# Depthwise convolution of the conformer mixer: part of one channel tile's taps moved from the tensor engine to the vector engine, with a rebalanced PSUM evacuation

A Trainium2 kernel in raw Bass, reviewed for correctness before it was run.

## The reference

~~~python
import jax, jax.numpy as jnp
from jax import lax
import numpy as np
D_MODEL = 1024
BATCH = 1
SEQ = 512
DEPTH = 4
CHUNK = 64
N_MIXERS = 3
CONV_A_WIDTH = 31
CONV_C_WIDTH = 3
SGU_BLOCK = 128
SGU_HEADS = 8
SGU_WIDTH = 2 * D_MODEL
SGU_GROUP = SGU_WIDTH // SGU_HEADS
D_FF = -(-8 * D_MODEL // (3 * 256)) * 256
D_PLE = 256
ALPHA = (2 * DEPTH) ** 0.25
BETA = (8 * DEPTH) ** -0.25
LN_EPS = 1e-5
N_A = (DEPTH + 2) // 3
N_B = (DEPTH + 1) // 3
N_C = DEPTH // 3
kernel_name = "interleaved_conv_sgu_shortconv_deepnorm_trunk"
def layer_norm(x, g, b):
    xf = x.astype(jnp.float32)
    mu = jnp.mean(xf, axis=-1, keepdims=True)
    xc = xf - mu
    var = jnp.mean(xc * xc, axis=-1, keepdims=True)
    y = xc * lax.rsqrt(var + LN_EPS) * g.astype(jnp.float32) + b.astype(jnp.float32)
    return y.astype(x.dtype)
def rms_norm(x, g):
    xf = x.astype(jnp.float32)
    y = xf * lax.rsqrt(jnp.mean(xf * xf, axis=-1, keepdims=True) + LN_EPS) * g.astype(jnp.float32)
    return y.astype(x.dtype)
def causal_depthwise_conv(x, w):
    k, c = w.shape
    return lax.conv_general_dilated(
        x, w[:, None, :].astype(x.dtype), window_strides=(1,), padding=[(k - 1, 0)],
        dimension_numbers=("NWC", "WIO", "NWC"), feature_group_count=c)
def mixer_conformer_conv(x, w_pw1, b_pw1, w_dw, b_dw, ln_g, ln_b, w_pw2):
    h = x @ w_pw1 + b_pw1
    a, g = jnp.split(h, 2, axis=-1)
    h = a * jax.nn.sigmoid(g)
    h = causal_depthwise_conv(h, w_dw) + b_dw
    h = jax.nn.silu(layer_norm(h, ln_g, ln_b))
    return h @ w_pw2
def mixer_sgu(x, w_in, b_in, ln_g, ln_b, w_s, b_s, w_out):
    bsz, seq, _ = x.shape
    z = jax.nn.gelu(x @ w_in + b_in)
    u, v = jnp.split(z, 2, axis=-1)
    v = layer_norm(v, ln_g, ln_b)
    v = v.reshape(bsz, seq // SGU_BLOCK, SGU_BLOCK, SGU_HEADS, SGU_GROUP)
    pos = jnp.arange(SGU_BLOCK) // CHUNK
    mask = pos[:, None] >= pos[None, :]
    w_m = jnp.where(mask[None], w_s, jnp.zeros_like(w_s))
    f = jnp.einsum("hts,bnshg->bnthg", w_m, v) + jnp.transpose(b_s)[None, None, :, :, None]
    return (u * f.reshape(bsz, seq, SGU_WIDTH)) @ w_out
def mixer_short_conv(x, w_in, w_conv, w_out):
    bg, cg, h = jnp.split(x @ w_in, 3, axis=-1)
    y = causal_depthwise_conv(cg * h, w_conv)
    return (bg * y) @ w_out
def swiglu(x, w_gate, w_up, w_down):
    return (jax.nn.silu(x @ w_gate) * (x @ w_up)) @ w_down
def setup_inputs(seed: int = 0) -> dict:
    key = jax.random.key(seed)
    ks = jax.random.split(key, 32)
    f32 = jnp.float32
    def nrm(k, shape, scale):
        return jax.random.normal(k, shape, f32) * scale
    D, E = D_MODEL, SGU_WIDTH
    return {
        "x": nrm(ks[0], (BATCH, SEQ, D), 1.0),
        "p": nrm(ks[1], (DEPTH, BATCH, SEQ, D_PLE), 1.0),
        "a_w_pw1": nrm(ks[2], (N_A, D, 2 * D), D ** -0.5),
        "a_b_pw1": nrm(ks[3], (N_A, 2 * D), 0.02),
        "a_w_dw": nrm(ks[4], (N_A, CONV_A_WIDTH, D), CONV_A_WIDTH ** -0.5),
        "a_b_dw": nrm(ks[5], (N_A, D), 0.02),
        "a_ln_g": 1.0 + nrm(ks[6], (N_A, D), 0.02),
        "a_ln_b": nrm(ks[7], (N_A, D), 0.02),
        "a_w_pw2": nrm(ks[8], (N_A, D, D), BETA * D ** -0.5),
        "b_w_in": nrm(ks[9], (N_B, D, 2 * E), D ** -0.5),
        "b_b_in": nrm(ks[10], (N_B, 2 * E), 0.02),
        "b_ln_g": 1.0 + nrm(ks[11], (N_B, E), 0.02),
        "b_ln_b": nrm(ks[12], (N_B, E), 0.02),
        "b_w_s": nrm(ks[13], (N_B, SGU_HEADS, SGU_BLOCK, SGU_BLOCK), SGU_BLOCK ** -0.5),
        "b_b_s": 1.0 + nrm(ks[14], (N_B, SGU_HEADS, SGU_BLOCK), 0.02),
        "b_w_out": nrm(ks[15], (N_B, E, D), BETA * E ** -0.5),
        "c_w_in": nrm(ks[16], (N_C, D, 3 * D), D ** -0.5),
        "c_w_conv": nrm(ks[17], (N_C, CONV_C_WIDTH, D), CONV_C_WIDTH ** -0.5),
        "c_w_out": nrm(ks[18], (N_C, D, D), BETA * D ** -0.5),
        "ln1_g": 1.0 + nrm(ks[19], (DEPTH, D), 0.02),
        "ln1_b": nrm(ks[20], (DEPTH, D), 0.02),
        "ln2_g": 1.0 + nrm(ks[21], (DEPTH, D), 0.02),
        "ln2_b": nrm(ks[22], (DEPTH, D), 0.02),
        "ffn_w_gate": nrm(ks[23], (DEPTH, D, D_FF), D ** -0.5),
        "ffn_w_up": nrm(ks[24], (DEPTH, D, D_FF), D ** -0.5),
        "ffn_w_down": nrm(ks[25], (DEPTH, D_FF, D), BETA * D_FF ** -0.5),
        "ple_w_gate": nrm(ks[26], (DEPTH, D, D), D ** -0.5),
        "ple_w_proj": nrm(ks[27], (DEPTH, D_PLE, D), D_PLE ** -0.5),
        "ple_norm_g": 1.0 + nrm(ks[28], (DEPTH, D), 0.02),
    }
def reference(x, p,
              a_w_pw1, a_b_pw1, a_w_dw, a_b_dw, a_ln_g, a_ln_b, a_w_pw2,
              b_w_in, b_b_in, b_ln_g, b_ln_b, b_w_s, b_b_s, b_w_out,
              c_w_in, c_w_conv, c_w_out,
              ln1_g, ln1_b, ln2_g, ln2_b,
              ffn_w_gate, ffn_w_up, ffn_w_down,
              ple_w_gate, ple_w_proj, ple_norm_g):
    for i in range(DEPTH):
        m, j = i % N_MIXERS, i // N_MIXERS
        if m == 0:
            h = mixer_conformer_conv(x, a_w_pw1[j], a_b_pw1[j], a_w_dw[j], a_b_dw[j],
                                     a_ln_g[j], a_ln_b[j], a_w_pw2[j])
        elif m == 1:
            h = mixer_sgu(x, b_w_in[j], b_b_in[j], b_ln_g[j], b_ln_b[j],
                          b_w_s[j], b_b_s[j], b_w_out[j])
        else:
            h = mixer_short_conv(x, c_w_in[j], c_w_conv[j], c_w_out[j])
        x = layer_norm(ALPHA * x + h, ln1_g[i], ln1_b[i])
        x = layer_norm(ALPHA * x + swiglu(x, ffn_w_gate[i], ffn_w_up[i], ffn_w_down[i]),
                       ln2_g[i], ln2_b[i])
        gate = jax.nn.sigmoid(x @ ple_w_gate[i])
        x = x + gate * rms_norm(p[i] @ ple_w_proj[i], ple_norm_g[i])
    return x
_drawn_inputs = setup_inputs
def setup_inputs(seed=0):
    import zlib
    import numpy as np
    out = dict(_drawn_inputs(seed))
    spreads = {}
    factors = {'a_b_pw1': 8.0,
     'a_b_dw': 8.0,
     'a_ln_g': 54.896,
     'a_ln_b': 55.532,
     'b_b_in': 8.0,
     'b_ln_g': 64.0,
     'b_ln_b': 64.0,
     'b_b_s': 64.0,
     'ple_norm_g': 3.228,
     'ln1_g': 3.374,
     'ln1_b': 3.429,
     'ln2_g': 3.327,
     'ln2_b': 3.459}
    for name, (base, spread) in spreads.items():
        noise = np.random.default_rng([zlib.crc32(name.encode()), seed]).standard_normal(out[name].shape)
        drawn = base * np.exp(spread * noise) if base else spread * noise
        out[name] = __import__('jax').numpy.asarray(drawn.astype(out[name].dtype))
    for name, factor in factors.items():
        out[name] = (out[name] * factor).astype(out[name].dtype)
    return out
~~~

## The kernel before

This version passed the check below.

Parts that the change does not touch are left out, as marked.

~~~python
from contextlib import ExitStack
import concourse.bass as bass
from concourse import mybir
ALU = mybir.AluOpType
ACT = mybir.ActivationFunctionType
F32 = mybir.dt.float32
F32R = mybir.dt.float32r
P = 128
BANK = 512
D_MODEL = 1024
SEQ = 512
DEPTH = 4
CHUNK = 64
X_PIECES = ((0, 1), (1, 1), (2, 2), (4, 2), (6, 2))
TAPS_A = 31
TAPS_C = 3
PHASES = 4
ROWS = P // PHASES
STEPS = TAPS_A + PHASES - 1
BLOCKS = TAPS_A + 2 * (PHASES - 1)
QUADS = (2, 3, 4, 5, 6, 7)
A_BLOCKS = 5
PAIR_ROWS = P // 2
PAIR_STEPS = TAPS_A + 1
SEGMENT = P
SEGMENTS = ((0, None), (1, None), (2, None), (3, None), (4, None), (5, 0), (5, 1))
WHOLE = 5
CENTRE_IN, CENTRE_AT = 3, 14
STATS_AT = 12
A_SHIFT = 16
LAST = len(SEGMENTS) - 1
Z_READY = 3 + len(SEGMENTS) - 2
SQ_READY = len(SEGMENTS) - 1
SGU_BLOCK = 128
SGU_HEADS = 8
SGU_WIDTH = 2 * D_MODEL
D_FF = 2816
D_PLE = 256
ALPHA = (2 * DEPTH) ** 0.25
EPS = 1e-5
DT = D_MODEL // P
FT = D_FF // P
ET = SGU_WIDTH // P
TT = SEQ // P
PAD = TAPS_A - 1
UK = 2
RING = 6
TILES = 4
LEAD = 4
HALF = SEQ // 2
SKEW = 4
AHEAD = RING - SKEW
PLAIN = 2
PAIRS = D_FF // P - 2 * PLAIN
PAIR_UNITS = 2
SPLIT_AT = 2 * PLAIN
WORK = 3
# ... lines 58 to 72 left out
def plan():
    stages, freed = [], {}
    at = {"unit": 0, "g": 0, "mark": 0, "x": DT, "gate": 0, "prod": 0, "halves": 0, "apply": 0, "whole": 0, "pair": 0}
    def stage(kind, layer, k_tiles, n_groups, source=DT, skip=None, first=0):
        s = Stage(kind, layer, k_tiles)
        s.src0 = at["x"] - source
# ... lines 79 to 155 left out
ROW_LIST = [("ln1_g", DEPTH), ("ln1_b", DEPTH), ("ln2_g", DEPTH), ("ln2_b", DEPTH), ("ple_norm_g", DEPTH),
# ... lines 157 to 159 left out
N_ROWS = 0
# ... lines 161 to 163 left out
ROW_TILES = -(-N_ROWS // P)
N_ROW_DMAS = sum((ROW0[_name] + _n * DT - 1) // P - ROW0[_name] // P + 1 for _name, _n in ROW_LIST)
def trunk(nc, ins, out):
# ... lines 167 to 171 left out
    with ctx:
# ... lines 173 to 207 left out
        psum = ctx.enter_context(nc.psum_tensor("psum", [P, 8 * BANK], F32))
# ... lines 209 to 211 left out
        lo_u = [w_lo[:, r * UK * BANK:(r + 1) * UK * BANK] for r in range(RING)]
        def tiles(t, m, n=1, width=SEQ):
            return t[:, m * width:(m + n) * width]
        def tile3(t, m, n, width=SEQ):
            return tiles(t, m, n, width).rearrange("p (n s) -> p n s", n=n)
        def many(ap, n):
            return ap.rearrange("p (o w) -> p o w", o=1).broadcast_to([P, n, ap.shape[1]])
        def bank(g, j, n=1):
# ... lines 220 to 247 left out
        def normed_pair(s, q, h):
            t, m = normed_tile(s, 2 * q)
            return tile3h(t, m, 2, h)
        def col(name, vec, m=0):
            c = ROW0[name] + vec * DT + m
            return prm[:, c:c + 1]
        HL = FT
        CONV_AT = 8 * SEQ
        CW = PAD + SEQ + 2
        conv_x = h_f32[:, CONV_AT:CONV_AT + DT * CW].rearrange("p (m s) -> p m s", m=DT)
        CONV_Y = HL + 8
        PROJ, PROJ_SQ = DT, 0
        V_BIAS, ROW_SUM, B_S, W_T, W_S = HL + 10, HL + 14, HL + 16, HL + 18, HL + 20
# ... lines 261 to 266 left out
        SPLIT_LOW = CONV_AT + DT * CW
        BLOCK_WORDS = BLOCKS * ROWS
# ... lines 269 to 274 left out
        SPLIT_HIGH = (CONV_Y + DT) * SEQ
# ... lines 276 to 285 left out
        def rows(ap, r):
            return ap[r * ROWS:(r + 1) * ROWS]
        def segment_bank(s, i, r):
            return bank(s.taps_g + i % 2, r)[:, 0:SEGMENT]
        def moves(s, i, high):
# ... lines 291 to 293 left out
            return [(y[r * size:(r + 1) * size, n_q - 1 - j, at:at + SEGMENT],
                     segment_bank(s, i, r)[j * size:(j + 1) * size])
                    for r in range(n_q // 2 * high, n_q // 2 * (high + 1)) for j in range(n_q)]
        def moved(s, i):
            return len(SEGMENTS) * (s.layer // 3) + i + 1
        def mean_bank(s):
            return bank(s.taps_g, 0, 2).rearrange("p (h s) -> p h s", h=2)[:, :, SEQ // PHASES:SEQ // PHASES + HALF]
        def square(m):
            return tiles(h_f32, m - TILES)
        def prm_taps(s):
            c = ROW0["a_w_dw"] + s.layer // 3 * TAPS_A * DT
            return prm[:, c:c + TAPS_A * DT]
        SUM_HI, SUM_LO = SPLIT_AT + 2, SPLIT_AT + 2 + 2 * TILES
# ... lines 307 to 327 left out
        MIX_FIRST = TILES
        MIX_SPLITS = (2 * TILES - 1, 3 * TILES - 1)
# ... lines 330 to 337 left out
        OUT_PARTS = ((0, 4), (4, 2), (6, 2))
# ... lines 339 to 372 left out
        def sem(name):
            return ctx.enter_context(nc.semaphore(name))
# ... lines 375 to 472 left out
        class Steps:
            def __init__(self, eng, s):
                self.eng, self.s, self.n = eng, s, 0
            def add(self, ins_):
                ins_.then_inc(self.s, 1)
                self.n += 1
            def settle(self, back=0):
                if self.n > back:
                    self.eng.wait_ge(self.s, self.n - back)
        def w_src(stage):
            L, k = stage.layer, stage.kind
# ... lines 484 to 505 left out
        def _(sp):
# ... lines 507 to 551 left out
            for s in stages:
                for grp in s.groups:
                    for ku in range(grp.units):
# ... lines 555 to 572 left out
                        if s.kind == "ple_gate" and s.layer == 0 and grp.index == 1 and ku == 1:
                            sp.wait_ge(pe_done, s.groups[0].mark)
                            sp.dma_start(tiles(h_f32, V_BIAS, 4), ins["b_b_in"][0:1, SGU_WIDTH:2 * SGU_WIDTH]
                                         .broadcast_to([P, SGU_WIDTH])).then_inc(sgu_landed, 16)
                            sp.dma_start(tiles(h_f32, B_S, 2), ins["b_b_s"].rearrange("a h t -> a (h t)")
                                         .broadcast_to([P, SGU_HEADS * SGU_BLOCK])).then_inc(sgu_landed, 16)
                            sp.dma_start(tiles(h_f32, W_S, 2).rearrange("p (h s) -> p h s", h=SGU_HEADS),
                                         ins["b_w_s"][0].rearrange("h t s -> t h s")).then_inc(sgu_landed, 16)
# ... lines 581 to 586 left out
        def _(pool):
# ... lines 588 to 590 left out
            pool.affine_select(out=ident[:, :], in_=ident[:, :], compare_op=ALU.not_equal, fill=1.0,
                               base=0, pattern=[[-1, P]], channel_multiplier=1).then_inc(const_ready, 1)
            pool.memset(rep[:, :], 0.0).then_inc(const_ready, 1)
            pool.wait_ge(const_ready, 4)
# ... lines 595 to 607 left out
        def _(pe):
# ... lines 609 to 625 left out
            def take_half(g):
                if g >= 2:
                    name, count = freed[g - 2]
                    pe.wait_ge(by_name[name], count)
                elif g == 1:
                    pe.wait_ge(prm_ready, 2)
# ... lines 632 to 636 left out
            def unit_by_k(s, grp, ku, waits, last=None, between=None):
                slot, by_token = (grp.unit + ku) % RING, s.kind == "sgu_v"
                first = grp.unit == 0
                for a in range(UK):
# ... lines 641 to 660 left out
                    for j in range(TILES):
# ... lines 662 to 664 left out
                        done = pe.matmul(bank(grp.g, j), st_hi, mv_hi, start=False, stop=(ku == last and a == UK - 1),
                                         skip_group_check=by_tiles(grp))
                    if a == 0 and between is not None:
                        between()
                done.then_inc(pe_done, 1)
# ... lines 670 to 695 left out
            def centre(s):
                pe.wait_ge(moved_low, moved(s, CENTRE_IN - 1))
                pe.wait_ge(ysum_ready, s.layer // 3 + 1)
                for h in range(2):
                    last = pe.matmul(mean_bank(s)[:, h], ones_r[:, :], hcol(ysum, h), start=True, stop=True)
                last.then_inc(centre_done, 1)
            def conv_stats(s, h):
                pe.wait_ge(moved_high, moved(s, LAST - 1 + h))
                pe.wait_ge(conv_sums, 4 * (s.layer // 3) + 2 * h + 1)
                pe.matmul(hcol(half_bank(s, h, 0), h), ones[:, :], hcol(tiles(tmp, 5), h), start=True, stop=True)\
                    .then_inc(half_stats, 1)
                pe.wait_ge(conv_sums, 4 * (s.layer // 3) + 2 * h + 2)
                pe.matmul(hcol(half_bank(s, h, 1), h), ones[:, :], hcol(tiles(tmp, 4), h), start=True, stop=True)\
                    .then_inc(half_stats, 1)
            def quad_tap(s, i, e):
                n = SEGMENTS[i][0]
                for r in range(PHASES):
                    moving = rows(conv_phases(n), r)[:, e % PHASES, e // PHASES:e // PHASES + SEGMENT]
                    block = rows(tap_blocks(n), r)[:, e * ROWS:e * ROWS + P]
                    last = pe.matmul(segment_bank(s, i, r), block, moving, start=(e == 0), stop=(e == STEPS - 1))
                return last
            def pair_tap(s, i, e):
                n, at = SEGMENTS[i][0], e // 2 + SEGMENT * SEGMENTS[i][1]
                for r in range(2):
                    own = slice(r * PAIR_ROWS, (r + 1) * PAIR_ROWS)
                    last = pe.matmul(segment_bank(s, i, r), tap_blocks(n)[own, e * PAIR_ROWS:e * PAIR_ROWS + P],
                                     conv_phases(n)[own, e % 2, at:at + SEGMENT], start=(e == 0), stop=(e == PAIR_STEPS - 1))
                return last
            def conv_taps(s):
                c = s.layer // 3
                pe.wait_ge(pe_done, s.groups[-1].end())
                for i, (n, h) in enumerate(SEGMENTS):
                    if i < 2:
                        take_half(s.taps_g + i)
                    else:
                        pe.wait_ge(moved_high, moved(s, i - 2))
                        pe.wait_ge(moved_low, moved(s, i - 2))
                    if i == CENTRE_IN + 1:
                        pe.wait_ge(centre_saved, c + 1)
                    pe.wait_ge(conv_phased, len(QUADS) * c + n + 1)
                    pe.wait_ge(blocks_made, len(QUADS) * c + n + 1)
                    for e in range(STEPS if h is None else PAIR_STEPS):
                        last = quad_tap(s, i, e) if h is None else pair_tap(s, i, e)
                        if i == CENTRE_IN and e == CENTRE_AT:
                            centre(s)
                        if i == LAST and e == STATS_AT:
                            conv_stats(s, 0)
                    last.then_inc(taps_done, 1)
            def centre_half(s, h):
                pe.wait_ge(y_ready, 2 * s.norm + h + 1)
                if s.kind == "ffn_out" and h == 0:
                    pe.wait_ge(proj_freed, 2 * s.layer + 2)
                pe.matmul(hcol(centre_bank(s, h), 0), ones_r[:, :], hcol(ysum, h),
                          start=True, stop=True).then_inc(y_centred, 1)
            def stats_half(s, h):
                sum_z, sum_sq = hcol(half_bank(s, h, 0), 0), hcol(half_bank(s, h, 1), 0)
                if h == 0:
                    if s.groups[-1].whole is not None:
                        pe.wait_ge(z_whole, 2 * s.groups[-1].whole + 2)
                    pe.wait_ge(half_sums, 3 * s.norm + 1)
# ... lines 756 to 774 left out
            def starts(grp, k, j, h):
                first = k == (UK * (grp.units - SKEW) if grp.whole is not None else 0)
                return first and (h == 0 if by_tiles(grp) else j % 2 == 0)
            def half_by_k(s, grp, ku, h, normed=None, between=None):
                slot = (grp.unit + ku) % RING
                for a in range(UK):
                    k = ku * UK + a
                    hi, lo = source(s, k)
                    if normed is not None:
                        pe.wait_ge(half_hi, DT * (2 * normed.apply + h) + k + 1)
                    for j in range(TILES):
                        half_term(grp, slot, a, j, h, lo_u, hi, start=starts(grp, k, j, h))
                        half_term(grp, slot, a, j, h, hi_u, hi)
                    if normed is not None:
                        pe.wait_ge(half_lo, TILES * (2 * normed.apply + h) + k // 2 + 1)
                    for j in range(TILES):
                        done = half_term(grp, slot, a, j, h, hi_u, lo)
                    if a == 0 and between is not None:
                        between()
                return done
# ... lines 795 to 925 left out
            def embed(s):
                name, count = freed[s.groups[0].g - 1]
                pe.wait_ge(by_name[name], count)
                pe.wait_ge(p_landed, 16 * (s.layer + 1))
                for k in range(2):
# ... lines 931 to 1005 left out
        def _(act):
# ... lines 1007 to 1056 left out
            def conv_by_phase(s, n):
                act.wait_ge(prod_ready, s.prod0 + QUADS[n] // 2 + 1)
                act.copy(conv_phases(n), by_phase(conv_x[:, QUADS[n], :], n_phases(n))).then_inc(conv_phased, 1)
            def move(s, i, high):
                act.wait_ge(taps_done, moved(s, i))
                for y, out_of in moves(s, i, high):
                    last = act.copy(y, out_of)
                last.then_inc(moved_high if high else moved_low, 1)
            def save_centre(s):
                act.wait_ge(centre_done, s.layer // 3 + 1)
# ... lines 1067 to 1142 left out
            def conv_norm(s):
# ... lines 1144 to 1157 left out
                for q in range(TILES):
                    half_affine_pair(s, 1, q)
            def hi_of(ready, count, out, tile):
                act.wait_ge(ready, count)
                act.copy(out, tile).then_inc(x_hi_ready, 1)
            def plain_gate(s, grp):
                act.wait_ge(pe_done, grp.tile(1))
# ... lines 1165 to 1210 left out
            def epilogue(s, grp):
                g = grp.g
                if s.kind == "conv_in":
                    for i in range(2):
                        act.wait_ge(pe_done, grp.tile(2 + i))
                        ins_ = act.activation(tiles(tmp, 2 * (g % 2) + i), bank(g, 2 + i), ACT.Sigmoid,
                                              bias=col("a_b_pw1", 2 * (s.layer // 3) + 1, 2 * grp.index + i))
                        own.add(ins_) if i == 0 else ins_.then_inc(gate_ready, 1)
                    if grp.index == 3:
                        act.wait_ge(pe_done, s.groups[-1].end())
                        conv_by_phase(s, 4)
                        conv_by_phase(s, 5)
                        split_more(AHEAD)
                        for i in range(2):
                            move(s, i, 1)
                            move(s, i, 0)
                        move(s, 2, 0)
                        save_centre(s)
                        conv_squares(s)
                        act.wait_ge(moved_high, moved(s, 2))
                        move(s, 3, 1)
                        conv_square(s, 4)
                        move(s, 4, 1)
                        act.wait_ge(moved_low, moved(s, 3))
                        move(s, 4, 0)
                        conv_square(s, 5)
                        conv_square(s, 6)
                        conv_norm(s)
                if s.kind == "short_in":
                    act.wait_ge(pe_done, grp.tile(1))
                    act.copy(tiles(tmp, 2 * (g % 2), 2), bank(g, 0, 2)).then_inc(gate_ready, 1)
                if s.kind == "short_gate":
                    act.wait_ge(prod_ready, s.prod0 + grp.index + 1)
                    for m in range(TILES * grp.index, TILES * (grp.index + 1)):
                        act.copy(tiles(a_hi, m), tiles(h_f32, CONV_Y + m)).then_inc(x_hi_ready, 1)
                if s.kind == "sgu_u":
                    for j in range(TILES):
                        f = TILES * grp.index + j
                        act.wait_ge(pe_done, grp.tile(j))
                        ins_ = act.activation(tiles(h_f32, u_tile(f)[0]), bank(g, j), ACT.Gelu_apprx_tanh,
                                              bias=col("b_b_in", f // DT, f % DT))
                        own.add(ins_) if j < TILES - 1 else ins_.then_inc(gelu_u, 1)
                    if grp.index in (1, 3):
# ... lines 1254 to 1264 left out
                if s.kind == "ple_gate":
                    if grp.index == 1:
                        act.wait_ge(upd_ready, DT * s.layer + TILES)
                    if s is stages[-1] and grp.index == 1:
                        act.wait_ge(out_t_done, 1)
                        act.copy(out_sb(*OUT_PARTS[0]), out_psum(*OUT_PARTS[0])).then_inc(out_copied, 1)
                    for j in range(TILES if s is stages[-1] and grp.index == 1 else 0):
                        act.wait_ge(pe_done, grp.tile(j))
                        act.activation(tiles(tmp, j), bank(g, j), ACT.Sigmoid).then_inc(gate_ready, 1)
                    for h in range(0 if s is stages[-1] and grp.index == 1 else 2):
                        act.wait_ge(pe_done, grp.tile(2 * h + 1))
# ... lines 1276 to 1286 left out
            def mixer_out(s):
                first, last = s.groups
                if s.layer % 3 == 0:
                    split_to(last.unit + AHEAD)
# ... lines 1291 to 1357 left out
        def _(dve):
            own = Steps(dve, dve_step)
            def lo_of(ready, count, out_lo, x, out_hi):
                dve.wait_ge(ready, count)
                dve.tensor_tensor(out_lo, x, out_hi.bitcast(F32), ALU.subtract).then_inc(x_ready, 1)
            lo_end = [0]
# ... lines 1364 to 1400 left out
            def pair_outputs(s, p):
                grp, work = s.groups[p], pair_work(p)
                halves = bank(grp.g, 0, TILES)
                def up_first():
                    dve.wait_ge(pe_done, grp.end())
                    dve.wait_ge(pair_first, PAIRS * s.layer + p + 1)
                    own.add(dve.tensor_tensor(every_other(work, 0), many(piece(work, 1), 2), blocks2(piece(halves, 2, 2)), ALU.add))
                def up_second():
                    own.settle()
                    own.add(dve.tensor_tensor(every_other(work, 1), many(piece(work, 2), 2), blocks2(piece(halves, 5, 2)), ALU.add))
                def up_last():
                    own.settle()
                    own.add(dve.tensor_tensor(piece(work, 1), piece(work, 1), piece(halves, 1), ALU.add))
                def gate():
                    dve.tensor_tensor(blocks2(piece(work, 2, 2)), many(piece(work, 3), 2), blocks2(piece(halves, 4, 2)), ALU.add)\
                       .then_inc(pair_out, 1)
                return up_first, up_second, up_last, gate
            def pair_product(s, p):
                work = pair_work(p)
                own.settle()
                dve.wait_ge(pair_gate, PAIRS * s.layer + p + 1)
                dve.tensor_tensor(tiles(h_f32, HL + SPLIT_AT + p), tiles(work, 0), tiles(work, 1), ALU.mult).then_inc(pair_prod, 1)
            def first_weight_lo(a, ready, done):
                dve.wait_ge(ready, 1)
# ... lines 1425 to 1438 left out
                    dve.wait_ge(xf_ready, i + 1)
                    lo_of(x_hi_ready, i + 1, tiles(h_lo, i), tiles(xf, i), tiles(h_hi, i))
            lo_to(RING)
            dve.wait_ge(prm_ready, 2)
            def three(ap, n):
                return ap.rearrange("p (n s) -> p n s", n=n)
            def wait_moved(s, i):
                dve.wait_ge(moved_high, moved(s, i))
                dve.wait_ge(moved_low, moved(s, i))
            def conv_bias(s, m):
                return col("a_b_dw", s.layer // 3, m)
            def conv_tile(m, n=1):
                return tiles(h_f32, CONV_Y + m, n)
            def move(s, i, high):
                dve.wait_ge(taps_done, moved(s, i))
                for y, out_of in moves(s, i, high):
                    last = dve.tensor_copy(y, out_of)
                last.then_inc(moved_high if high else moved_low, 1)
            def centre_sum(s):
                own.settle()
                wait_moved(s, 0)
                wait_moved(s, 1)
                for m in range(2):
                    own.add(dve.scalar_tensor_tensor(tiles(tmp, 4 + m), conv_tile(2 + m), conv_bias(s, 2 + m), conv_tile(m),
                                                     ALU.add, ALU.add))
                own.settle()
                dve.tensor_tensor(ysum[:, :], tiles(tmp, 4), tiles(tmp, 5), ALU.add).then_inc(ysum_ready, 1)
            def make_blocks(s, n):
                edge, pattern = (PHASES - 1, rep[:, :]) if n < A_BLOCKS else (1, rep_pair)
                width = pattern.shape[1]
                blocks = tap_blocks(n).rearrange("p (k s) -> p k s", s=width)
                taps = prm_taps(s).rearrange("p (k m) -> p k m", m=DT)[:, :, QUADS[n]:QUADS[n] + 1]
                dve.wait_ge(const_ready, 7 + PHASES)
                own.add(dve.memset(blocks[:, 0:edge], 0.0))
                own.add(dve.memset(blocks[:, TAPS_A + edge:TAPS_A + 2 * edge], 0.0))
                dve.tensor_tensor(blocks[:, edge:edge + TAPS_A], many(pattern, TAPS_A),
                                  taps.broadcast_to([P, TAPS_A, width]), ALU.mult).then_inc(blocks_made, 1)
            def place_centred(s, m, h=None):
                part = (lambda ap: ap) if h is None else (lambda ap: hcol(ap, h))
                y = part(conv_tile(m))
                dve.scalar_tensor_tensor(y, y, conv_bias(s, m), part(mean[:, :]), ALU.add, ALU.subtract).then_inc(z_ready, 1)
            def conv_sums_of(s):
                c = s.layer // 3
                z0 = Z_READY * c
                sum_sq, sum_z, both = tiles(tmp, 4), tiles(tmp, 5), tiles(tmp, 4, 2)
                move(s, 2, 1)
                dve.wait_ge(centre_saved, c + 1)
                dve.tensor_tensor(three(conv_tile(0, 2), 2), three(conv_tile(0, 2), 2), many(mean[:, :], 2), ALU.subtract)\
                   .then_inc(z_ready, 1)
                place_centred(s, 2)
                place_centred(s, 3)
                wait_moved(s, 2)
                place_centred(s, 4)
                move(s, 3, 0)
                dve.wait_ge(z_ready, z0 + 3)
                own.add(dve.tensor_tensor(both, conv_tile(0, 2), conv_tile(2, 2), ALU.add))
                own.settle()
                own.add(dve.tensor_tensor(sum_z, sum_sq, sum_z, ALU.add))
                wait_moved(s, 3)
                place_centred(s, 5)
                dve.wait_ge(sq_ready, SQ_READY * c + 1)
                own.add(dve.tensor_tensor(tiles(tmp, 0, 2), tiles(tmp, 0, 2), tiles(tmp, 2, 2), ALU.add))
                dve.wait_ge(z_ready, z0 + 4)
                own.settle(back=1)
                own.add(dve.tensor_tensor(sum_z, sum_z, conv_tile(4), ALU.add))
                own.settle(back=1)
                own.add(dve.tensor_tensor(sum_sq, tiles(tmp, 0), tiles(tmp, 1), ALU.add))
                dve.wait_ge(z_ready, z0 + 5)
                own.settle(back=1)
                own.add(dve.tensor_tensor(sum_z, sum_z, conv_tile(5), ALU.add))
                dve.wait_ge(sq_ready, SQ_READY * c + 2)
                own.settle(back=1)
                own.add(dve.tensor_tensor(sum_sq, sum_sq, square(4), ALU.add))
                wait_moved(s, 4)
                place_centred(s, 6)
                dve.wait_ge(sq_ready, SQ_READY * c + 3)
                own.settle()
                own.add(dve.tensor_tensor(sum_sq, sum_sq, square(5), ALU.add))
                dve.wait_ge(z_ready, z0 + 6)
                own.add(dve.tensor_tensor(sum_z, sum_z, conv_tile(6), ALU.add))
                dve.wait_ge(sq_ready, SQ_READY * c + 4)
                own.settle(back=1)
                own.add(dve.tensor_tensor(sum_sq, sum_sq, square(6), ALU.add))
            def move_half(s, i):
                move(s, i, 0)
                wait_moved(s, i)
                place_centred(s, QUADS[SEGMENTS[i][0]], SEGMENTS[i][1])
            def add_half(s, i):
                c, m, h = s.layer // 3, QUADS[SEGMENTS[i][0]], SEGMENTS[i][1]
                dve.wait_ge(z_ready, Z_READY * c + i + 2)
                own.settle()
                ins_ = dve.tensor_tensor(hcol(tiles(tmp, 5), h), hcol(tiles(tmp, 5), h), hcol(conv_tile(m), h), ALU.add)
                ins_.then_inc(conv_sums, 1)
            def add_half_square(s, i):
                c, m, h = s.layer // 3, QUADS[SEGMENTS[i][0]], SEGMENTS[i][1]
                dve.wait_ge(sq_ready, SQ_READY * c + i)
                own.settle()
# ... lines 1536 to 1559 left out
            def enter_half(s, grp, h):
                for q in range(2):
                    if h == 0:
                        dve.wait_ge(enter_done, TILES * (s.layer // 3) + 2 * q + 2)
                    else:
                        dve.wait_ge(pe_done, grp.tile(2 * q + 1))
                    z = tile3h(xf, 2 * q, 2, h)
                    own.add(dve.scalar_tensor_tensor(z, z, ALPHA, pair_bank(grp.g, q, h), ALU.mult, ALU.add))
                own.settle()
                own.add(dve.tensor_tensor(tile3h(tmp, 4, 2, h), tile3h(xf, 0, 2, h), tile3h(xf, 2, 2, h), ALU.add))
# ... lines 1570 to 1572 left out
            def last_enter(s, grp):
                for q in range(2):
                    dve.wait_ge(pe_done, grp.tile(2 * q + 1))
# ... lines 1576 to 1583 left out
            def half_centre(s, h):
                dve.wait_ge(centre_kept, 2 * s.norm + h + 1)
                z = tile3h(xf, 0, 4, h)
                dve.tensor_tensor(z, z, many(hcol(mean, h), 4), ALU.subtract).then_inc(z_centred, 1)
                z = tile3h(xf, 4, 4, h)
                own.add(dve.scalar_tensor_tensor(z, z, ALPHA, many(hcol(mean, h), 4), ALU.mult, ALU.subtract))
# ... lines 1590 to 1600 left out
            def half_evict(s, grp, h):
                own.settle()
                for q in range(2):
                    if h == 0:
                        dve.wait_ge(half_done, TILES * s.norm + 2 * q + 2)
                    else:
                        dve.wait_ge(pe_done, grp.tile(2 * q + 1))
# ... lines 1608 to 1640 left out
            def half_scale(s, h, q):
# ... lines 1642 to 1644 left out
                z = normed_pair(s, q, h)
                dve.tensor_tensor(z, z, many(hcol(rstd, h), 2), ALU.mult).then_inc(half_norm, 1)
            def half_lo_pair(s, h, q):
                dve.wait_ge(half_affine, DT * (2 * s.apply + h) + 2 * q + 2)
# ... lines 1649 to 1770 left out
            def proj_out(s, i):
                dve.wait_ge(pe_done, s.groups[i].end())
                dve.tensor_copy(tiles(a_f32, PROJ + TILES * i, 4), bank(s.groups[i].g, 0, 4)).then_inc(proj_freed, 1)
            def convolve(s, m0, w_name, w0, first, end, taps, bias, fresh=True, lo_end_at=0):
                for k in range(first, end):
                    if k > first and (k - first) % 3 == 0:
# ... lines 1777 to 1813 left out
            def plain_product(s, grp):
                gate, m = tiles(tmp, 2 * (grp.g % 2), 2), HL + 2 * grp.index
                dve.wait_ge(pe_done, grp.tile(3))
# ... lines 1817 to 1820 left out
                else:
                    dve.tensor_tensor(tiles(h_f32, m, 2), bank(grp.g, 2, 2), gate, ALU.mult).then_inc(prod_ready, 1)
            def hidden_lo(ready, count, ku):
                dve.wait_ge(ready, count)
                dve.tensor_tensor(tiles(h_lo, 2 * ku, 2), tiles(h_f32, HL + 2 * ku, 2), tiles(h_hi, 2 * ku, 2).bitcast(F32),
                                  ALU.subtract).then_inc(hidden_ready, 1)
# ... lines 1827 to 1861 left out
            def epilogue(s, grp):
                g = grp.g
                if s.kind in ("conv_in", "short_in") and grp.index == 0:
                    dve.wait_ge(pe_done, grp.mark + 1)
                    own.add(dve.memset(conv_x[:, :, 0:PAD], 0.0))
                    own.add(dve.memset(conv_x[:, :, PAD + SEQ:CW], 0.0))
                if s.kind == "short_in":
                    m0 = 2 * grp.index
                    dve.wait_ge(gate_ready, s.gate0 + grp.index + 1)
                    dve.wait_ge(pe_done, grp.end())
                    dve.tensor_tensor(conv_x[:, m0:m0 + 2, PAD:PAD + SEQ], banks3(g, 2, 2),
                                      three(tiles(tmp, 2 * (g % 2), 2), 2), ALU.mult).then_inc(prod_ready, 1)
                    dve.wait_ge(prod_ready, s.prod0 + grp.index + 1)
                    own.settle()
                    convolve(s, m0, "c_w_conv", 0, 0, TAPS_C, TAPS_C, None)
                if s.kind == "conv_in":
                    w = ("a_w_dw", s.layer // 3 * TAPS_A)
                    if grp.index == 0:
                        gated_input(s, s.groups[0])
                        own.settle()
                        ahead = s.groups[3].unit + s.groups[3].units + LEAD
                        convolve(s, 0, *w, 0, 10, TAPS_A, "a_b_dw", lo_end_at=ahead)
                        make_blocks(s, 0)
                        make_blocks(s, 1)
                        gated_input(s, s.groups[1])
                        convolve(s, 0, *w, 10, 21, TAPS_A, "a_b_dw", fresh=False, lo_end_at=ahead)
                    if grp.index == 2:
                        gated_input(s, s.groups[2])
                        ahead = s.groups[3].unit + s.groups[3].units + LEAD
                        lo_more()
                        convolve(s, 0, *w, 21, 24, TAPS_A, "a_b_dw", fresh=False, lo_end_at=ahead)
                        make_blocks(s, 2)
                        lo_more()
                        convolve(s, 0, *w, 24, TAPS_A, TAPS_A, "a_b_dw", fresh=False, lo_end_at=ahead)
                        make_blocks(s, 3)
                        gated_input(s, s.groups[3])
                        make_blocks(s, 4)
                        make_blocks(s, 5)
                        lo_to(ahead)
                        lo_more(AHEAD)
                        centre_sum(s)
                    if grp.index == 3:
                        conv_sums_of(s)
                        conv_norm(s)
                if s.kind == "short_gate":
                    own.settle()
                    y4 = tiles(h_f32, CONV_Y + TILES * grp.index, 4)
                    dve.wait_ge(pe_done, grp.end())
                    dve.tensor_tensor(y4, y4, bank(g, 0, 4), ALU.mult).then_inc(prod_ready, 1)
                    for m in range(TILES * grp.index, TILES * (grp.index + 1)):
                        lo_of(x_hi_ready, s.out0 + m + 1, tiles(a_lo, m), tiles(h_f32, CONV_Y + m), tiles(a_hi, m))
                if s.kind == "sgu_v":
                    q = grp.index
                    vq = v[:, :, q * BANK:(q + 1) * BANK]
                    if q == 0:
                        dve.wait_ge(sgu_landed, 48)
                        dve.wait_ge(rowsum_done, 1)
                        dve.tensor_scalar(tiles(h_f32, ROW_SUM, 2), bank(s.table_g, 2, 2), float(D_MODEL), None,
                                          ALU.mult).then_inc(rowsum_saved, 1)
                        dve.wait_ge(rowsum_saved, 1)
                    dve.wait_ge(pe_done, grp.end())
                    dve.tensor_tensor(vq, banks3(g, 0, 4), many(tiles(h_f32, V_BIAS + q), 4), ALU.add)\
                       .then_inc(vsum_ready, 1)
                    dve.wait_ge(gelu_v, q + 1)
# ... lines 1926 to 1933 left out
                if s.kind == "ple_gate":
                    by_tile = s is stages[-1] and grp.index == 1
                    for j in range(TILES + 1):
                        m = TILES * grp.index + j
                        if j < TILES:
                            dve.wait_ge(gate_ready, s.gate0 + 2 * grp.index + (j if by_tile else j // 2) + 1)
                            own.add(dve.scalar_tensor_tensor(tiles(tmp, j), tiles(a_f32, PROJ + m),
                                                             col("ple_norm_g", s.layer, m), tiles(tmp, j),
                                                             ALU.mult, ALU.mult))
                            own.settle()
                            dve.tensor_tensor(tiles(xf, m), tiles(xf, m), tiles(tmp, j), ALU.add).then_inc(upd_ready, 1)
                        if j >= 1 and s.layer < DEPTH - 1:
                            lo_of(x_hi_ready, s.out0 + m, tiles(h_lo, m - 1), tiles(xf, m - 1), tiles(h_hi, m - 1))
            def sgu_norm():
# ... lines 1948 to 1959 left out
                for t in range(TT):
                    dve.tensor_scalar(v[:, t, :], v[:, t, :], small[:, 108 + t:109 + t], small[:, 112 + t:113 + t],
                                      ALU.mult, ALU.add).then_inc(v_ready, 1)
                for f in range(ET):
                    head = f * P // (SGU_WIDTH // SGU_HEADS)
# ... lines 1965 to 1969 left out
            def turn_mix(s):
# ... lines 1971 to 1974 left out
                dve.memset(later, 0.0).then_inc(ws_t_ready, 1)
            def sgu_gate(s, first, end):
                own.settle()
                def gated_lo(f):
                    _, low, m = u_tile(f)
                    lo_of(x_hi_ready, s.out0 + f + 1, tiles(low, m), tiles(tmp, 4 + f % 2), uf_hi(f))
                for f in range(first, end + 1):
# ... lines 1982 to 1984 left out
                    if f < end:
# ... lines 1986 to 1994 left out
                        own.settle()
                        dve.tensor_tensor(uf, uf, tiles(h_f32, u_tile(f)[0]), ALU.mult).then_inc(uf_ready, 1)
                        dve.wait_ge(uf_ready, f + 1)
                    if f > first and f - 1 not in MIX_SPLITS:
# ... lines 1999 to 2020 left out
_INS = ["x", "p", "a_w_pw1", "a_b_pw1", "a_w_dw", "a_b_dw", "a_ln_g", "a_ln_b", "a_w_pw2",
# ... lines 2022 to 2024 left out
def kernel(**inputs):
# ... lines 2026 to 2030 left out
    for name in _INS:
        a = _np.ascontiguousarray(inputs[name])
        arrays[f"in_{name}_dram"] = a
        ins[name] = nc.dram_tensor(f"in_{name}_dram", a.shape, mybir.dt.from_np(a.dtype), kind="ExternalInput").ap()
    out = nc.dram_tensor("out_0_dram", (1, SEQ, D_MODEL), F32, kind="ExternalOutput").ap()
# ... lines 2036 to 2039 left out
~~~

## The change

The 31-tap depthwise convolution runs channel tiles 2 to 7 on the tensor engine as block-Toeplitz matmuls. This change takes the first `VECTOR_TAPS = 12` taps of tile 2 off that path: the vector engine computes them into two alternating partial sums in `tmp`. It adds the partial sums to the tile once the shortened matmul chain has been moved out of PSUM. The low half of segment 4's evacuation also goes from ScalarE to VectorE, so that ScalarE can reach its squares sooner.

~~~diff
--- before.py
+++ after.py
@@ -22,8 +22,9 @@
 A_BLOCKS = 5
 PAIR_ROWS = P // 2
 PAIR_STEPS = TAPS_A + 1
 SEGMENT = P
+VECTOR_TAPS = 12
 SEGMENTS = ((0, None), (1, None), (2, None), (3, None), (4, None), (5, 0), (5, 1))
 WHOLE = 5
 CENTRE_IN, CENTRE_AT = 3, 14
 STATS_AT = 12
@@ -711,9 +712,9 @@
                 n = SEGMENTS[i][0]
                 for r in range(PHASES):
                     moving = rows(conv_phases(n), r)[:, e % PHASES, e // PHASES:e // PHASES + SEGMENT]
                     block = rows(tap_blocks(n), r)[:, e * ROWS:e * ROWS + P]
-                    last = pe.matmul(segment_bank(s, i, r), block, moving, start=(e == 0), stop=(e == STEPS - 1))
+                    last = pe.matmul(segment_bank(s, i, r), block, moving, start=(e == (VECTOR_TAPS if n == 0 else 0)), stop=(e == STEPS - 1))
                 return last
             def pair_tap(s, i, e):
                 n, at = SEGMENTS[i][0], e // 2 + SEGMENT * SEGMENTS[i][1]
                 for r in range(2):
@@ -733,9 +734,9 @@
                     if i == CENTRE_IN + 1:
                         pe.wait_ge(centre_saved, c + 1)
                     pe.wait_ge(conv_phased, len(QUADS) * c + n + 1)
                     pe.wait_ge(blocks_made, len(QUADS) * c + n + 1)
-                    for e in range(STEPS if h is None else PAIR_STEPS):
+                    for e in range(VECTOR_TAPS if n == 0 else 0, STEPS if h is None else PAIR_STEPS):
                         last = quad_tap(s, i, e) if h is None else pair_tap(s, i, e)
                         if i == CENTRE_IN and e == CENTRE_AT:
                             centre(s)
                         if i == LAST and e == STATS_AT:
@@ -1230,10 +1231,8 @@
                         act.wait_ge(moved_high, moved(s, 2))
                         move(s, 3, 1)
                         conv_square(s, 4)
                         move(s, 4, 1)
-                        act.wait_ge(moved_low, moved(s, 3))
-                        move(s, 4, 0)
                         conv_square(s, 5)
                         conv_square(s, 6)
                         conv_norm(s)
                 if s.kind == "short_in":
@@ -1453,11 +1452,22 @@
                 dve.wait_ge(taps_done, moved(s, i))
                 for y, out_of in moves(s, i, high):
                     last = dve.tensor_copy(y, out_of)
                 last.then_inc(moved_high if high else moved_low, 1)
+            def first_taps(s, m):
+                for k in range(VECTOR_TAPS):
+                    own.settle(back=1)
+                    x, w, y = conv_x[:, m, k:k + SEQ], col("a_w_dw", s.layer // 3 * TAPS_A + k, m), tiles(tmp, 4 + k % 2)
+                    if k < 2:
+                        own.add(dve.tensor_scalar(y, x, w, None, ALU.mult))
+                    else:
+                        own.add(dve.scalar_tensor_tensor(y, x, w, y, ALU.mult, ALU.add))
             def centre_sum(s):
                 own.settle()
                 wait_moved(s, 0)
+                for i in range(2):
+                    own.add(dve.tensor_tensor(conv_tile(QUADS[0]), conv_tile(QUADS[0]), tiles(tmp, 4 + i), ALU.add))
+                    own.settle()
                 wait_moved(s, 1)
                 for m in range(2):
                     own.add(dve.scalar_tensor_tensor(tiles(tmp, 4 + m), conv_tile(2 + m), conv_bias(s, 2 + m), conv_tile(m),
                                                      ALU.add, ALU.add))
@@ -1466,14 +1476,16 @@
             def make_blocks(s, n):
                 edge, pattern = (PHASES - 1, rep[:, :]) if n < A_BLOCKS else (1, rep_pair)
                 width = pattern.shape[1]
                 blocks = tap_blocks(n).rearrange("p (k s) -> p k s", s=width)
-                taps = prm_taps(s).rearrange("p (k m) -> p k m", m=DT)[:, :, QUADS[n]:QUADS[n] + 1]
                 dve.wait_ge(const_ready, 7 + PHASES)
-                own.add(dve.memset(blocks[:, 0:edge], 0.0))
+                first = VECTOR_TAPS if n == 0 else 0
+                own.add(dve.memset(blocks[:, first:first + edge], 0.0))
                 own.add(dve.memset(blocks[:, TAPS_A + edge:TAPS_A + 2 * edge], 0.0))
-                dve.tensor_tensor(blocks[:, edge:edge + TAPS_A], many(pattern, TAPS_A),
-                                  taps.broadcast_to([P, TAPS_A, width]), ALU.mult).then_inc(blocks_made, 1)
+                count = TAPS_A - first
+                taps = prm_taps(s).rearrange("p (k m) -> p k m", m=DT)[:, first:TAPS_A, QUADS[n]:QUADS[n] + 1]
+                dve.tensor_tensor(blocks[:, edge + first:edge + TAPS_A], many(pattern, count),
+                                  taps.broadcast_to([P, count, width]), ALU.mult).then_inc(blocks_made, 1)
             def place_centred(s, m, h=None):
                 part = (lambda ap: ap) if h is None else (lambda ap: hcol(ap, h))
                 y = part(conv_tile(m))
                 dve.scalar_tensor_tensor(y, y, conv_bias(s, m), part(mean[:, :]), ALU.add, ALU.subtract).then_inc(z_ready, 1)
@@ -1508,8 +1520,9 @@
                 own.add(dve.tensor_tensor(sum_z, sum_z, conv_tile(5), ALU.add))
                 dve.wait_ge(sq_ready, SQ_READY * c + 2)
                 own.settle(back=1)
                 own.add(dve.tensor_tensor(sum_sq, sum_sq, square(4), ALU.add))
+                move(s, 4, 0)
                 wait_moved(s, 4)
                 place_centred(s, 6)
                 dve.wait_ge(sq_ready, SQ_READY * c + 3)
                 own.settle()
@@ -1898,8 +1911,9 @@
                         make_blocks(s, 4)
                         make_blocks(s, 5)
                         lo_to(ahead)
                         lo_more(AHEAD)
+                        first_taps(s, QUADS[0])
                         centre_sum(s)
                     if grp.index == 3:
                         conv_sums_of(s)
                         conv_norm(s)
~~~

## The check

The check is the build for the chip, then a run in the instruction-level simulator with its race detector on. The run must end, and the outputs must be finite and agree with the reference within bounds. The ways it can end:

A. it passes
B. a data race: two accesses to the same memory (SBUF, PSUM or DRAM) that nothing orders, a PSUM bank conflict among them
C. a semaphore race: a wait that different increments can meet, or an increment or clear that is not ordered with a wait and can change what the wait sees
D. deadlock or hang: instructions wait on each other for ever, whether the build finds the cycle, the simulator stops, or the run times out
E. NaN or inf turns up in an output or on the way
F. wrong values: finite, but they differ from the reference by more than the check allows
G. a read of memory that was never written or still holds another tile's data, or an access out of bounds
H. the build refuses the kernel: no space, an operand or instruction that the hardware rules do not allow, or a check of the builder such as low-precision accumulation
I. the chip stops the program with an error

## The review, before the run

**Tap split (values).** `quad_tap` makes column group j from block `e + j`, and block b holds tap b − 3. Tap 12 is first needed at e = 12, j = 3, which is block 15. At e = 12 the column groups j = 0, 1, 2 read blocks 12, 13, 14, which would be taps 9, 10, 11 and must be zero.
- `blocks[:, first:first + edge]` clears exactly blocks 12 to 14.
- `blocks[:, edge + first:edge + TAPS_A]` fills 15 to 33 with taps 12 to 30, 19 on both sides.
- Blocks 34 to 36 are cleared as before. The last step, e = 33, reads columns 1056 to 1183 of 1184.
- Blocks 0 to 11 stay unwritten, and nothing reads them.
- `start` moved to e = 12 together with the loop range. Segments with n ≠ 0 keep 0.

The vector side covers k = 0 to 11 with `conv_x[:, m, k:k + SEQ]`, causal because PAD is 30. The weight column is `c * 31 + k`, the same layout as `prm_taps`. Every tap is counted once, in full fp32.

**First-tap chain.** k = 0 and 1 initialise tmp 4 and 5. From k = 2, each step reads the tile written two steps earlier. `own.settle(back=1)` leaves only the immediately preceding step outstanding, so that write has landed. `centre_sum` opens with a full `own.settle()`, and each in-place add into `conv_tile(QUADS[0])` is followed by another. tmp 4 and 5 are therefore read before the loop over m overwrites them.

**conv_x tile 2.** `gated_input(s, s.groups[1])` writes it on the same engine, long before. The steps settled since then are later VectorE instructions, so it has landed. The padding memsets are also settled. ScalarE only reads it, in `conv_by_phase`. The squares of tiles 4 to 7 go to `h_f32` tiles 0 to 3, below `CONV_AT`.

**tmp 4 and 5, earlier users.** These are now written before `wait_moved`, which makes this the least trusted place because some placement code is not shown. The sigmoids use only tmp 0 to 3. Tensor-engine readers from earlier stages precede the conv_in matmuls that VectorE has waited for. ScalarE readers precede the gate that `gated_input` consumes. The 37-block tap buffer (1184 words) does not fit in these two tiles (1024 words). The visible bases `SPLIT_LOW` and `SPLIT_HIGH` point into `h_f32`.

**conv_tile(2).** ScalarE writes both halves. `wait_moved(s, 0)` covers both semaphores before the in-place add. `ysum`, `place_centred(s, 2)` and the squares come after, so the mean and the variance include the added taps.

**moved_low.** Per layer the increments are ScalarE for segments 0, 1, 2 and VectorE for 3, 4, 5, 6, seven as before. VectorE passes `wait_moved(s, 2)` before `move(s, 3, 0)` and `wait_moved(s, 3)` before `move(s, 4, 0)`, so the order is fixed. The removed ScalarE wait served only the move that left with it. `moved_high` is unchanged.

**PSUM.** Segment 4 lies in `taps_g`. VectorE reads banks 0 and 1 while ScalarE reads 2 and 3 and segment 5 is written in two of the other four banks. The Trainium skill's PSUM page makes simultaneous engine access to one bank and quadrant an error; the banks here differ. Segment 6 reuses `taps_g` only after both `moved(s, 4)` waits. The mean columns in banks 0 and 1 were read before `centre_saved`, which the tensor engine awaits before segment 4.

**Deadlock.** VectorE's `move(s, 4, 0)` follows its wait for `sq_ready` 2. ScalarE gives that in `conv_square(s, 4)`, ahead of its own `move(s, 4, 1)`. Besides its `conv_phased` and `blocks_made`, which are given before any move, segment 4 needs only `moved(s, 2)` and `centre_saved`. Segment 3's `centre` needs `ysum_ready`, which needs segments 0 and 1 only. `first_taps` waits on no other engine. There is no cycle.

**Build.** `tensor_scalar` with a [P, 1] pointer and `scalar_tensor_tensor` are used in forms that already exist. Their operands start at partition 0, and the shapes agree.

Chances: A 89, B 4, C 1, D 1, E 0.5, F 2, G 1, H 1, I 0.5.

Forecast: A

## The result

The version passed the check. It also gave the right result on a Trainium2 chip.

## Which parts matter

Each of these was run through the same check:

- the change without its part at lines 715 to 737 (from `last = pe.matmul(segment_bank(s, i, r), block, moving, start=(e == 0),`) of the kernel before: read memory that it had not written, or went out of bounds ("RuntimeError: Attempt to read data for sbuf tensor a_f32_59 (id: 16) accessed memory that's potentially conflicting with /   - a_hi_55 (line 178, ")
- the change without its part at lines 1234 to 1235 (from `act.wait_ge(moved_low, moved(s, 3))`) of the kernel before: failed with a data race ("PsumBankConflict: PSUM bank conflict (core 0): Activation READ(psum) and the earlier DVE READ(psum) both use PSUM bank 0, partitions 0-31, and nothing orders them: the earlier instruction is DVE instruction #175 and engine Activation is only synchronized with DVE instructions through #166. Two engines may not access one 2048-byte PSUM bank within the same 32-partition quadrant at the same time, reads included and whether or not their bytes overlap (here partitions 0-31 on DVE and 0-31 on Activation): the bank is one single-ported RAM per partition and th")
- the change without its part at lines 1470 to 1475 (from `taps = prm_taps(s).rearrange("p (k m) -> p k m", m=DT)[:, :, QUADS[n]:`) of the kernel before: gave wrong values ("output 0 (1, 512, 1024): relative error 1.977e-01 (under 2e-2 is asked for); farthest at (0, 478, 593): -6.147249221801758 for -0.24834585189819336")

## Why

The passing run and the three runs with a part left out show that three edits are needed: which blocks are built, which must agree with which steps the tensor engine runs, and who moves segment 4.

**Step range against built blocks.** `STEPS` is 34, so segment 0 now runs e = 12 to 33, which is 22 steps. `quad_tap` reads blocks e to e + 3 through `tap_blocks(n)`, so the lowest block read is 12 and the highest is 36. `make_blocks` for n = 0 clears blocks 12 to 14, fills 15 to 33 and clears 34 to 36. Blocks 0 to 11 are left as they are.

With the old range and old `start` put back, the simulator stopped on a read of `a_f32_59` "potentially conflicting with" `a_hi_55`. That agrees with steps from e = 0 reading blocks this layer no longer writes, in memory that last held another tensor. The placement lines are left out, so the link to those exact bytes is inferred. Moving only the range and keeping `start=(e == 0)` would have left the chain without a matmul that has `start` set; that was not run.

**The three zero blocks.** Block b holds tap b − 3. From e = 12, column group j = 0 reads blocks 12, 13 and 14; j = 1 reads 13 and 14 of them; j = 2 reads 14. With the old `make_blocks`, those blocks hold taps 9, 10 and 11, which `first_taps` has also computed. Three of the four output phases then count up to three taps twice. The run without this part gave finite values at relative error 1.977e-01, so the cleared blocks are needed for the values. No access was refused there, because every block was written.

**One mover for segment 4.** The change adds `move(s, 4, 0)` on the vector engine and removes it from ScalarE. With the ScalarE copy kept, the detector reported an Activation read and an earlier DVE read of PSUM bank 0, partitions 0-31, with nothing ordering them. This agrees with both engines copying the low banks of segment 4.

Reads alone are enough for this fault. A second copy would also have added an eighth increment to `moved_low`, where `moved(s, i)` counts seven per layer. In the passing version ScalarE gives counts 1 to 3 and the vector engine 4 to 7. `wait_moved(s, 2)` stands before `move(s, 3, 0)`, so the order is fixed.

**The partial sums.** `first_taps` alternates between tmp 4 and tmp 5. `own.settle(back=1)` leaves only the preceding step open, while each step reads the tile written two steps earlier. `centre_sum` settles fully, waits with `wait_moved(s, 0)`, and settles after each in-place add. Only then does it reuse tmp 4 and 5 for the centre sum. A looser settle in `first_taps`, or an add placed after the loop over m, would have broken this; neither was run.

**Not settled.** No run leaves out `first_taps`, the two adds in `centre_sum`, or the new `move(s, 4, 0)` on the vector engine. That all earlier readers of tmp 4 and 5 are ordered rests on the clean pass of the whole version, since some of that code is left out. Whether the change saves time is not shown.

## On a chip

The version also gave the right result on a Trainium2 chip, so correctness is not left to the simulator alone. The Trainium skill's PSUM page says that colliding reads of one bank and quadrant raise an error and mostly return wrong data, so the bank conflict of the second left-out run would be a real fault on the chip whenever the two reads overlap in time; no chip run of that variant is shown. Speed on the chip is not shown.

## The review in hindsight

The forecast was right. Two steps decided it. The first was the block count: blocks 12 to 14 "would be taps 9, 10, 11 and must be zero", and the run with the old `make_blocks` confirmed it through wrong values. The second was the seven increments of `moved_low` with a single mover per segment; the run with the ScalarE copy kept failed on that double move.

Two statements were weaker than they looked. "The 37-block tap buffer (1184 words) does not fit in these two tiles" does not rule out an overlap with them, since `tmp` has at least six tiles. The remark that the visible bases "point into `h_f32`" was offered as support, yet the first left-out run stopped on a read of `a_f32_59`, so at least some tap blocks probably lie elsewhere. The safety of tmp 4 and 5 was left as the least trusted place, and the clean pass closed it rather than that argument.

The line "Blocks 0 to 11 stay unwritten, and nothing reads them" named the exact dependence that the first left-out run broke.

## What to carry to other kernels

When part of a sum moves to another engine, count the terms on both sides, including the border blocks that a shifted window reads at its new first steps: one left-out run here counted taps twice and gave finite wrong values. Change the range of the consumer together with the range that is built, because a skipped part of a buffer may hold another tensor's data. When an evacuation moves between engines, remove the old copy in the same change and recount the increments; two reads of one PSUM bank and quadrant on different engines already conflict when nothing orders them.
